# A change to a kernel

A Trainium2 kernel in Tile. Each change is traced through the code before it is run; then its result is given, and at the end why.

## The inputs

From the reference program:

~~~python
D_MODEL = 1024
BATCH = 1
SEQ = 512
DEPTH = 1
N_MEM = 256
RMS_EPS = 1e-6
GN_EPS = 1e-5
ATT_HEADS = 8
ATT_HEAD_DIM = 64
ATT_WIDTH = ATT_HEADS * ATT_HEAD_DIM
ROT_DIM = ATT_HEAD_DIM // 4
ROPE_THETA = 500000.0
DILATED_PATTERNS = ((128, 1), (512, 4), (2048, 16))
RET_HEADS = 4
RET_HEAD_DIM = 128
RET_WIDTH = RET_HEADS * RET_HEAD_DIM
RET_CHUNK = 128
RET_ROPE_THETA = 10000.0
MIX_WIDTH = ATT_WIDTH + RET_WIDTH
IN_PROJ_WIDTH = 3 * ATT_WIDTH + 4 * RET_WIDTH
XATT_HEADS = 4
XATT_HEAD_DIM = D_MODEL // XATT_HEADS
FFN_HIDDEN = -(-(8 * D_MODEL) // (3 * 256)) * 256
kernel_name = "hymba_dilated_retention_hybrid_layer"
_drawn_inputs = setup_inputs
def setup_inputs(seed: int = 0) -> dict:
    key = jax.random.key(seed)
    ks = jax.random.split(key, 20)
    def w(k, shape, fan_in):
        return jax.random.normal(k, shape, jnp.float32) * (fan_in ** -0.5)
    def gain(k, n):
        return 1.0 + 0.05 * jax.random.normal(k, (DEPTH, n), jnp.float32)
    return {
        "x": jax.random.normal(ks[0], (BATCH, SEQ, D_MODEL), jnp.float32),
        "mem": jax.random.normal(ks[1], (BATCH, N_MEM, D_MODEL), jnp.float32),
        "pre_mix_g": gain(ks[2], D_MODEL),
        "post_mix_g": gain(ks[3], D_MODEL),
        "w_in": w(ks[4], (DEPTH, D_MODEL, IN_PROJ_WIDTH), D_MODEL),
        "attn_gn_g": gain(ks[5], ATT_WIDTH),
        "ret_gn_g": gain(ks[6], RET_WIDTH),
        "w_out": w(ks[7], (DEPTH, MIX_WIDTH, D_MODEL), MIX_WIDTH),
        "pre_mem_g": gain(ks[8], D_MODEL),
        "post_mem_g": gain(ks[9], D_MODEL),
        "mem_norm_g": gain(ks[10], D_MODEL),
        "w_q_mem": w(ks[11], (DEPTH, D_MODEL, D_MODEL), D_MODEL),
        "w_kv_mem": w(ks[12], (DEPTH, D_MODEL, 2 * D_MODEL), D_MODEL),
        "w_o_mem": w(ks[13], (DEPTH, D_MODEL, D_MODEL), D_MODEL),
        "pre_ffn_g": gain(ks[14], D_MODEL),
        "post_ffn_g": gain(ks[15], D_MODEL),
        "w_gate_up": w(ks[16], (DEPTH, D_MODEL, 2 * FFN_HIDDEN), D_MODEL),
        "w_down": w(ks[17], (DEPTH, FFN_HIDDEN, D_MODEL), FFN_HIDDEN),
    }
def setup_inputs(seed=0):
    import zlib
    import numpy as np
    out = dict(_drawn_inputs(seed))
    spreads = {}
    factors = {'ret_gn_g': 2.731}
    for name, (base, spread) in spreads.items():
        noise = np.random.default_rng([zlib.crc32(name.encode()), seed]).standard_normal(out[name].shape)
        drawn = base * np.exp(spread * noise) if base else spread * noise
        out[name] = __import__('jax').numpy.asarray(drawn.astype(out[name].dtype))
    for name, factor in factors.items():
        out[name] = (out[name] * factor).astype(out[name].dtype)
    return out
~~~

## The kernel

This version passes the check below.

~~~python
import math
from contextlib import ExitStack
import numpy as np
import concourse.bass as bass
import concourse.tile as tile
from concourse import mybir
from concourse.masks import make_identity
from concourse._compat import with_exitstack
F32 = mybir.dt.float32
F32R = mybir.dt.float32r
BF16 = mybir.dt.bfloat16
I32 = mybir.dt.int32
AF = mybir.ActivationFunctionType
ALU = mybir.AluOpType
AX = mybir.AxisListType
P = 128
D = 1024
S = 512
NM = 256
KT = D // P
TB = S // P
AH, AD = 8, 64
RH, RD = 4, 128
ROT = 16
XH, XD = 4, 256
FF = 2816
FT = FF // P
EPS = 1e-6
GN_EPS = 1e-5
PATTERNS = ((128, 1), (512, 4), (2048, 16))
NEG = -1.0e30
@with_exitstack
def hybrid_layer(ctx, tc, t, out):
    nc = tc.nc
    cp = ctx.enter_context(tc.tile_pool(name="cp", bufs=1))
    up = ctx.enter_context(tc.tile_pool(name="up", bufs=21))
    rawp = ctx.enter_context(tc.tile_pool(name="rawp", bufs=2))
    wk = ctx.enter_context(tc.tile_pool(name="wk", bufs=4))
    sm = ctx.enter_context(tc.tile_pool(name="sm", bufs=4))
    psp = ctx.enter_context(tc.tile_pool(name="psp", bufs=8, space=bass.MemoryType.PSUM))
    cnt = [0]
    def uname(p):
        cnt[0] += 1
        return f"{p}{cnt[0]}"
    def bank(name):
        return psp.tile([P, 512], F32, tag="ps", name=uname(name))
    def unit(name, dt=F32):
        return up.tile([P, 2048], dt, tag="u", name=uname(name))
    def pair(name):
        return unit(name + "h", F32R), unit(name + "l", F32R)
    def work(name):
        return wk.tile([P, 512], F32, tag="w2k", name=uname(name))
    def row(name):
        return wk.tile([P, D], F32, tag="w4k", name=uname(name), bufs=2)
    def junk():
        return wk.tile([P, D], BF16, tag="junk", name=uname("junk"), bufs=1)
    def small(shape, name):
        big = math.prod(shape[1:]) > 8
        return sm.tile(shape, F32, tag="big" if big else "tiny", name=uname(name), bufs=2 if big else 32)
    def cut(pr, *idx):
        return pr[0][idx], pr[1][idx]
    def part(pr, c0, n):
        return pr[0][:, c0:c0 + n], pr[1][:, c0:c0 + n]
    def mm3(o, sta, mov, start, stop):
        (sh, sl), (mh, ml) = sta, mov
        nc.tensor.matmul(o, lhsT=sh, rhs=mh, start=start, stop=False)
        nc.tensor.matmul(o, lhsT=sh, rhs=ml, start=False, stop=False)
        nc.tensor.matmul(o, lhsT=sl, rhs=mh, start=False, stop=stop)
    def split(src, hi, lo, scale=None):
        if scale is None:
            nc.scalar.copy(hi, src)
            nc.vector.tensor_sub(lo, src, hi.bitcast(F32))
        else:
            nc.scalar.mul(hi, src, scale)
            nc.vector.scalar_tensor_tensor(lo, src, scale, hi.bitcast(F32), op0=ALU.mult, op1=ALU.subtract)
    chunks = [(name, i) for name, idx in (
        ("w_in", range(14)), ("w_kv", range(8)), ("w_out", (2, 3, 0, 1)), ("w_q", range(4)), ("w_o", range(4)),
        ("w_gu", range(FT)), ("w_dn", range(FT // 2))) for i in idx]
    loaded = {}
    def load(pieces=1, swap=False):
        key = chunks.pop(0)
        src = t[key[0]][key[1]]
        raw = rawp.tile([P, 2048], F32, tag="raw", name=uname("raw"))
        w = pair("w")
        n = 2048 // pieces
        for i in range(pieces):
            c = slice(i * n, (i + 1) * n)
            nc.sync.dma_start(raw[:, c], src[:, c])
        n = 2048 // max(2, pieces)
        for i in range(max(2, pieces)):
            c = slice(i * n, (i + 1) * n)
            if swap and i == 0:
                nc.vector.tensor_copy(w[0][:, c], raw[:, c])
                nc.vector.tensor_sub(w[1][:, c], raw[:, c], w[0][:, c].bitcast(F32))
            else:
                split(raw[:, c], w[0][:, c], w[1][:, c])
        loaded[key] = w
    def take(name, i, ahead=2):
        while (name, i) not in loaded:
            load()
        while chunks and len(loaded) - 1 < ahead:
            load()
        return loaded.pop((name, i))
    def ahead(name, i):
        while (name, i) in chunks:
            load()
    def rsqrt(v, n, name, e=None):
        e = e or nc.vector
        y = small([P, n], name + "y")
        w = small([P, n], name + "w")
        if n == 1:
            nv = small([P, 1], name + "n")
            e.tensor_scalar(y.bitcast(I32), v.bitcast(I32), -0.5, 1597463007.0, op0=ALU.mult, op1=ALU.add)
            e.tensor_scalar_mul(nv, v, -0.5)
            for _ in range(3):
                e.tensor_scalar(w, y, y, nv, op0=ALU.mult, op1=ALU.mult)
                e.tensor_scalar(y, w, 1.5, y, op0=ALU.add, op1=ALU.mult)
            return y
        nc.vector.tensor_scalar(y.bitcast(I32), v.bitcast(I32), -0.5, 1597463007.0, op0=ALU.mult, op1=ALU.add)
        for _ in range(3):
            nc.vector.tensor_mul(w, y, y)
            nc.vector.scalar_tensor_tensor(w, w, -0.5, v, op0=ALU.mult, op1=ALU.mult)
            nc.vector.scalar_tensor_tensor(y, w, 1.5, y, op0=ALU.add, op1=ALU.mult)
        return y
    def row_rstd(rows, n, width, name, eps=EPS, e=None):
        ss = small([P, n], name + "s")
        for i, r in enumerate(rows):
            nc.scalar.activation(junk()[:, :width], r, AF.Square, accum_out=ss[:, i:i + 1])
        v = small([P, n], name + "v")
        (e or nc.vector).tensor_scalar(v, ss, 1.0 / width, eps, op0=ALU.mult, op1=ALU.add)
        return rsqrt(v, n, name, e)
    def load_rows(name):
        x = [unit("x") for _ in range(2)]
        for i in range(2):
            nc.sync.dma_start(x[i].rearrange("p (b d) -> p b d", b=2),
                              t["x"][i * 256:(i + 1) * 256, :].rearrange("(b p) d -> p b d", p=P))
        return [x[b // 2][:, (b % 2) * D:(b % 2 + 1) * D] for b in range(TB)]
    def load_gain(name):
        g = wk.tile([P, D], F32, tag="g", name=uname("g"), bufs=2)
        src = t[name]
        nc.sync.dma_start(g, bass.AP(tensor=src.tensor, offset=src.offset, ap=[[0, P], [1, D]]))
        return g
    def bcast_row(col, n, dst):
        ps = bank("bc")
        for b in range(n):
            dg = wk.tile([P, P], F32, tag="diag", name=uname("diag"), bufs=1)
            nc.vector.tensor_scalar_mul(dg, ident, col[:, b:b + 1])
            nc.tensor.matmul(ps[:, b * P:(b + 1) * P], lhsT=ones, rhs=dg, start=True, stop=True)
        nc.vector.tensor_copy(dst, ps[:, :n * P])
    gT = cp.tile([P, 3, KT], F32, name="gT")
    nc.scalar.dma_start(gT, t["gT"])
    hT = [pair("hT") for _ in range(2)]
    def hx(k, c0, n):
        return part(hT[k // 4], (k % 4) * S + c0, n)
    def load_xT(k, between=None):
        raw = work("xraw")
        nc.sync.dma_start(raw, t["xT"][:, k, :])
        if between:
            between()
        split(raw, *hx(k, 0, S), gT[:, 0, k:k + 1])
    ident = cp.tile([P, P], F32, name="ident")
    ones = cp.tile([P, P], F32, name="ones")
    nc.gpsimd.memset(ones, 1.0)
    make_identity(nc, ident)
    nc.scalar.mul(junk()[:, :1], ones[:, :1], ones[:, :1])
    load_xT(0, lambda: load(4, True))
    load_xT(1)
    load_xT(2)
    load_xT(3)
    load(2)
    for k in range(4, KT):
        load_xT(k)
    load()
    x = load_rows("x")
    load()
    w_rqk = [take("w_in", i, 0) for i in range(4)]
    rope = unit("rope").rearrange("p (c s) -> p c s", c=4)
    nc.sync.dma_start(rope, t["rope"])
    warm = bank("warm")
    for _ in range(10):
        nc.tensor.matmul(warm[:, :P], lhsT=ones, rhs=ones, start=True, stop=True)
    rqT, rkT = unit("rqT"), unit("rkT")
    pss = [bank("rqk") for _ in range(8)]
    def rqk(f, k):
        w = w_rqk[k // 2]
        mm3(pss[f], part(w, (k % 2) * D + f * P, P), hx(k, 0, S), k == 0, k == KT - 1)
    for k in range(4):
        for f in range(8):
            rqk(f, k)
    ahead("w_in", 4)
    rstd0 = row_rstd(x, TB, D, "r0")
    rbc = None
    for f in range(8):
        for k in range(4, KT):
            rqk(f, k)
        ps = pss[f]
        if rbc is None:
            sc = work("sc")
            nc.scalar.copy(sc, ps)
            ps = sc
            pss[0] = None
            rbc = work("rbc")
            bcast_row(rstd0, TB, rbc)
            for i in range(4):
                nc.gpsimd.tensor_mul(rope[:, i, :], rope[:, i, :], rbc)
        dst = (rqT if f % 2 == 0 else rkT)[:, (f // 2) * S:(f // 2 + 1) * S]
        t1, t2 = work("t1"), work("t2")
        nc.vector.tensor_mul(t1, ps, rope[:, 0, :])
        nc.vector.tensor_mul(t2[0:64], ps[64:128], rope[64:128, 1, :])
        nc.vector.tensor_mul(t2[64:128], ps[0:64], rope[0:64, 1, :])
        nc.gpsimd.tensor_add(dst, t1, t2)
    w_rqk.clear()
    def tok_proj(c0, name, evict):
        ws = []
        def one(b):
            if b == 0:
                ws[:] = [take("w_in", c0, 1), take("w_in", c0 + 1, 2)]
            ps = bank(name)
            for k in range(KT):
                mm3(ps, hx(k, b * P, P), part(ws[k // 4], (k % 4) * 512, 512), k == 0, k == KT - 1)
            if b == TB - 1:
                ws.clear()
            evict(b, ps)
        return [lambda b=b: one(b) for b in range(TB)]
    rv, rg = unit("rv"), unit("rg")
    def evict_rv(b, ps):
        nc.scalar.mul(rv[:, b * 512:(b + 1) * 512], ps, rstd0[:, b:b + 1])
    def evict_rg(b, ps):
        nc.scalar.activation(rg[:, b * 512:(b + 1) * 512], ps, AF.Silu, scale=rstd0[:, b:b + 1])
    for f in tok_proj(4, "rv", evict_rv):
        f()
    rtab = unit("rtab")
    nc.sync.dma_start(rtab[:, :2 * 512], t["rtab"])
    decay, xi = (rtab[:, i * 512:(i + 1) * 512].rearrange("p (h s) -> p h s", h=RH) for i in range(2))
    zeta = cp.tile([P, RH], F32, name="zeta")
    nc.sync.dma_start(zeta, t["zeta"])
    lmask = cp.tile([P, S], F32, name="lmask")
    nc.sync.dma_start(lmask, t["lmask"])
    rgs = tok_proj(6, "rg", evict_rg)
    for f in rgs[:2]:
        f()
    yT = {}
    def yx(k, c0, n):
        return part(yT[k // 4], (k % 4) * S + c0, n)
    def y_transposed(src, k):
        if k // 4 not in yT:
            yT[k // 4] = pair("yT")
        ps = bank("yt")
        for b in range(TB):
            c = b * 512 + (k % 4) * P
            nc.tensor.transpose(ps[:, b * P:(b + 1) * P], src[:, c:c + P], ident)
        split(ps, *yx(k, 0, S), gT[:, 2, k:k + 1])
    off = [0, 512, 1024, 896]
    inn, key, state = {}, {}, {}
    def ret_inner(h):
        u = unit("ret")
        inn[h] = u
        ps, kt = bank("inn"), bank("kt")
        for c in range(TB):
            s0 = slice(h * S + c * P, h * S + (c + 1) * P)
            nc.tensor.matmul(ps[:, c * P:(c + 1) * P], lhsT=rkT[:, s0], rhs=rqT[:, s0], start=True, stop=True)
        for c in range(TB - 1):
            nc.tensor.transpose(kt[:, c * P:(c + 1) * P], rkT[:, h * S + c * P:h * S + (c + 1) * P], ident)
        nc.vector.tensor_mul(u[:, :512].rearrange("p (c s) -> p c s", c=TB), ps.rearrange("p (c s) -> p c s", c=TB),
                             decay[:, h, None, :].to_broadcast([P, TB, P]))
        nc.scalar.mul(u[:, 512:896], kt[:, :384], zeta[:, h:h + 1])
        nc.gpsimd.tensor_mul(u[:, 896:1280].rearrange("p (c s) -> p c s", c=TB - 1),
                             rqT[:, h * S + P:(h + 1) * S].rearrange("p (c s) -> p c s", c=TB - 1),
                             xi[:, h, None, :].to_broadcast([P, TB - 1, P]))
    def ret_state(h):
        u = inn[h]
        ps = bank("rs")
        for c in range(TB - 1):
            nc.tensor.matmul(ps[:, c * P:(c + 1) * P], lhsT=u[:, 512 + c * P:512 + (c + 1) * P],
                             rhs=rv[:, c * 512 + h * RD:c * 512 + (h + 1) * RD], start=True, stop=True)
        r = u[:, 1280:1664]
        nc.scalar.copy(r[:, :P], ps[:, :P])
        gamma = math.exp(P * math.log(1.0 - 2.0 ** (-5.0 - h)))
        for c in range(1, TB - 1):
            nc.vector.scalar_tensor_tensor(r[:, c * P:(c + 1) * P], r[:, (c - 1) * P:c * P], gamma,
                                           ps[:, c * P:(c + 1) * P], op0=ALU.mult, op1=ALU.add)
    def ret_outer(h):
        ro = bank("ro")
        u = inn.pop(h)
        st = small([P, TB, 6], "rst")
        mv = small([P, TB, 2], "rmv")
        for b in range(TB):
            o = ro[:, b * P:(b + 1) * P]
            nc.tensor.matmul(o, lhsT=u[:, b * P:(b + 1) * P], rhs=rv[:, b * 512 + h * RD:b * 512 + (h + 1) * RD],
                             start=True, stop=b == 0)
            if b:
                nc.tensor.matmul(o, lhsT=u[:, 896 + (b - 1) * P:896 + b * P], rhs=u[:, 1280 + (b - 1) * P:1280 + b * P],
                                 start=False, stop=True)
        for b in range(TB):
            nc.vector.bn_stats(st[:, b, :], ro[:, b * P:(b + 1) * P])
        for b in range(TB):
            nc.vector.bn_aggr(mv[:, b, :], st[:, b, :])
        v = small([P, TB], "rvv")
        nc.vector.tensor_scalar(v, mv[:, :, 1], GN_EPS, None, op0=ALU.add)
        rs = rsqrt(v, TB, "rr")
        z = work("rz")
        nb = small([P, TB], "rnb")
        nc.gpsimd.tensor_mul(nb, mv[:, :, 0], rs)
        nc.gpsimd.tensor_scalar_mul(nb, nb, -1.0)
        for b in range(TB):
            nc.scalar.activation(z[:, b * P:(b + 1) * P], ro[:, b * P:(b + 1) * P], AF.Identity,
                                 bias=nb[:, b:b + 1], scale=rs[:, b:b + 1])
        rgh = rg.rearrange("p (b h d) -> p b h d", b=TB, h=RH)[:, :, h, :]
        nc.gpsimd.tensor_mul(rgh, z.rearrange("p (b d) -> p b d", b=TB), rgh)
    def ret_out(h):
        y_transposed(rg, 4 + h)
    qk = [unit("qk", F32R) for _ in range(4)]
    kl = unit("kl", F32R)
    av = unit("av")
    ha, hb = slice(0, 64), slice(64, 128)
    def split_q(f, v):
        for i, (h, g) in enumerate(((ha, hb), (hb, ha))):
            o = qk[f][:, i * S:(i + 1) * S]
            nc.scalar.copy(o[h], v[h])
            nc.vector.tensor_sub(o[g], v[h], o[h].bitcast(F32))
    def split_k(f, v):
        for i, (h, g) in enumerate(((ha, hb), (hb, ha))):
            o = qk[f][:, (2 + i) * S:(3 + i) * S]
            nc.scalar.copy(o[h], v[h])
            nc.vector.tensor_sub(kl[h, f * S:(f + 1) * S], v[h], o[h].bitcast(F32))
            nc.scalar.copy(o[g], o[h].bitcast(F32))
    hr = ROT // 2
    swap = [*range(hr, ROT), *range(hr), *range(ROT, 32)]
    late = []
    def flush():
        while late:
            fn, f, v = late.pop()
            fn(f, v)
    def head_proj(c0, store, name):
        ws = {}
        def one(f):
            if f % 2 == 0:
                ws[0] = take("w_in", c0 + f // 2)
            w = ws[0]
            ps = bank(name)
            for k in range(KT):
                mm3(ps, part(w, k * 256 + (f % 2) * P, P), hx(k, 0, S), k == 0, k == KT - 1)
            t1, t2 = work("t1"), work("t2")
            nc.vector.tensor_mul(t1, ps, rope[:, 2, :])
            nc.vector.stream_shuffle(t2, ps, swap)
            e = nc.vector if f == 3 else nc.gpsimd
            e.tensor_mul(t2, t2, rope[:, 3, :])
            e.tensor_add(t1, t1, t2)
            flush()
            late.append((store, f, t1))
        return [lambda f=f: one(f) for f in range(4)]
    def evict_av(b, ps):
        nc.scalar.mul(av[:, b * 512:(b + 1) * 512], ps, rstd0[:, b:b + 1])
    scale = AD ** -0.5
    poff = [512 + 384, 1024, 512, 0]
    sbank = [(2, 0), (2, 256), (1, 0), (0, 0)]
    pts, pTs, oTb, lsum = {}, {}, {}, {}
    ya = unit("ya")
    def att_scores(h):
        pr, hh = h // 2, h % 2
        rows = slice(hh * 64, hh * 64 + 64)
        if hh == 0:
            lsum[pr] = small([P, TB, 2], "al")
        l = lsum[pr]
        pt = unit("p")
        mx = small([P, TB], "amx")
        nm = small([P, TB], "anm")
        bk = [bank("s") for _ in range(3)]
        for qb in (3, 2, 0, 1):
            n = (qb + 1) * P
            nn = max(n, 256)
            c = qk[pr][:, hh * S + qb * P:hh * S + (qb + 1) * P]
            ps = bk[sbank[qb][0]][:, sbank[qb][1]:sbank[qb][1] + nn]
            nc.tensor.matmul(ps, lhsT=c, rhs=qk[pr][:, (2 + hh) * S:(2 + hh) * S + nn], start=True, stop=False)
            nc.tensor.matmul(ps, lhsT=c[rows], rhs=kl[rows, pr * S:pr * S + nn], start=False, stop=True)
        for qb in (3, 2, 0, 1):
            n = (qb + 1) * P
            ps = bk[sbank[qb][0]][:, sbank[qb][1]:sbank[qb][1] + n]
            nc.vector.tensor_tensor_reduce(pt[:, poff[qb]:poff[qb] + n], ps, lmask[:, S - n:S], scale,
                                           -3.0e38, ALU.add, ALU.max, mx[:, qb:qb + 1])
        nc.vector.tensor_scalar_mul(nm, mx, -1.0)
        for qb in (3, 2, 0, 1):
            c = slice(poff[qb], poff[qb] + (qb + 1) * P)
            nc.scalar.activation(pt[:, c], pt[:, c], AF.Exp, bias=nm[:, qb:qb + 1], scale=1.0,
                                 accum_out=l[:, qb, hh:hh + 1])
        pts[h] = pt
    def att_transposes(h):
        pt = pts.pop(h)
        u = unit("pT")
        bk = [bank("ptr") for _ in range(3)]
        for kb in (0, 1, 3, 2):
            ps = bk[off[kb] // 512]
            for qb in range(kb, TB):
                o = off[kb] % 512 + (qb - kb) * P
                nc.tensor.transpose(ps[:, o:o + P], pt[:, poff[qb] + kb * P:poff[qb] + (kb + 1) * P], ident)
        nc.scalar.copy(u[:, 0:512], bk[0])
        nc.vector.tensor_copy(u[:, 512:1024], bk[1])
        nc.scalar.copy(u[:, 1024:1280], bk[2][:, :256])
        pTs[h] = u
    def att_values(h):
        pr, hh = h // 2, h % 2
        rows = slice(hh * 64, hh * 64 + 64)
        if hh == 0:
            oTb[pr] = bank("oT")
        u = pTs.pop(h)
        for kb in range(TB):
            nc.tensor.matmul(oTb[pr][rows, kb * P:S], lhsT=av[:, kb * 512 + h * AD:kb * 512 + (h + 1) * AD],
                             rhs=u[:, off[kb]:off[kb] + S - kb * P], start=kb == 0, stop=kb == TB - 1)
        if hh == 1:
            ot = work("ot")
            nc.scalar.copy(ot, oTb.pop(pr))
            oTb[pr] = ot
    def att_norm(pr):
        ot = oTb.pop(pr)
        l = lsum.pop(pr)
        ps = bank("otr")
        for b in range(TB):
            nc.tensor.transpose(ps[:, b * P:(b + 1) * P], ot[:, b * P:(b + 1) * P], ident)
        sq = work("sq")
        nc.scalar.activation(sq, ps, AF.Square)
        ss = small([P, TB, 2], "ass")
        nc.vector.tensor_reduce(ss, sq.rearrange("p (b h d) -> p b h d", b=TB, h=2), axis=AX.X, op=ALU.add)
        l2 = small([P, TB, 2], "al2")
        nc.vector.tensor_mul(l2, l, l)
        nc.vector.tensor_scalar_mul(l2, l2, EPS)
        v = small([P, TB * 2], "avv")
        nc.vector.scalar_tensor_tensor(v.rearrange("p (b h) -> p b h", b=TB), ss, 1.0 / AD, l2,
                                       op0=ALU.mult, op1=ALU.add)
        rs = rsqrt(v, TB * 2, "ar").rearrange("p (b h) -> p b h", b=TB)
        y = ya.rearrange("p (b q h d) -> p b q h d", b=TB, q=4, h=2)[:, :, pr]
        nc.vector.tensor_tensor(y,
                                ps.rearrange("p (b h d) -> p b h d", b=TB, h=2),
                                rs[:, :, :, None].to_broadcast([P, TB, 2, AD]), op=ALU.mult)
    def att_out(pr):
        y_transposed(ya, pr)
    mem = {}
    def mem_prepare():
        raw = rawp.tile([P, KT, NM], F32, tag="raw", name=uname("memTr"))
        nc.sync.dma_start(raw, t["memT"])
        m = pair("memT")
        for k in range(KT):
            split(raw[:, k, :], *part(m, k * NM, NM), gT[:, 1, k:k + 1])
        mem["T"] = m
        mem["k"], mem["v"] = pair("kT"), pair("vm")
    def mem_stats():
        mrow = rawp.tile([P, 2, D], F32, tag="raw", name=uname("mrow"))
        nc.sync.dma_start(mrow, t["mem"].rearrange("(b p) d -> p b d", p=P))
        mem["r"] = row_rstd([mrow[:, b, :] for b in range(2)], 2, D, "rm")
        mem["bc"] = cp.tile([P, NM], F32, name="mbc")
        bcast_row(mem["r"], 2, mem["bc"])
    def mem_keys(f):
        if f % 2 == 0:
            mem["w"] = take("w_kv", f // 2, 1)
        ps = bank("mk")
        for k in range(KT):
            mm3(ps[:, :NM], part(mem["w"], k * 256 + (f % 2) * P, P), part(mem["T"], k * NM, NM), k == 0, k == KT - 1)
        kf = work("kf")
        nc.vector.tensor_mul(kf[:, :NM], ps[:, :NM], mem["bc"])
        hi, lo = part(mem["k"], f * NM, NM)
        nc.scalar.copy(hi, kf[:, :NM])
        nc.gpsimd.tensor_sub(lo, kf[:, :NM], hi.bitcast(F32))
    def mem_values(c, b):
        if b == 0:
            mem["w"] = [take("w_kv", 4 + 2 * c + i, i) for i in range(2)]
        ps = bank("mv")
        for k in range(KT):
            mm3(ps, part(mem["T"], k * NM + b * P, P), part(mem["w"][k // 4], (k % 4) * 512, 512), k == 0, k == KT - 1)
        vf = work("vf")
        nc.scalar.mul(vf, ps, mem["r"][:, b:b + 1])
        hi, lo = part(mem["v"], b * D + c * 512, 512)
        nc.scalar.copy(hi, vf)
        nc.gpsimd.tensor_sub(lo, vf, hi.bitcast(F32))
    aq = head_proj(8, split_q, "aq")
    ak = head_proj(10, split_k, "ak")
    ret_inner(0)
    rgs[2]()
    ret_inner(1)
    ret_state(0)
    rgs[3]()
    mem_stats()
    rest = aq + ak
    for step in ((ret_outer, 0), None, (ret_state, 1), (ret_inner, 2), None, (ret_outer, 1), (ret_state, 2), None,
                 (ret_inner, 3), (ret_outer, 2), None, (ret_state, 3), None, (ret_outer, 3)):
        if step:
            step[0](step[1])
        else:
            rest.pop(0)()
    avs = tok_proj(12, "av", evict_av)
    for f in rest:
        f()
    avs[0]()
    flush()
    avs[1]()
    att_scores(0)
    avs[2]()
    att_scores(1)
    avs[3]()
    mem_prepare()
    fill = [lambda f=f: mem_keys(f) for f in range(8)] + [lambda c=c, b=b: mem_values(c, b) for c in range(2) for b in range(2)]
    def filler(n=1):
        for _ in range(n):
            if fill:
                fill.pop(0)()
    for i in range(AH):
        if i != 1:
            att_transposes(i)
        if i:
            filler()
        if i % 2 == 0 and i >= 2:
            att_norm(i // 2 - 1)
        if i + 2 < AH:
            att_scores(i + 2)
        if i == 0:
            att_transposes(1)
        if i % 3 == 2:
            filler()
        att_values(i)
    x = load_rows("x")
    g1 = load_gain("post_mix_g")
    ret_out(0)
    att_norm(3)
    ret_out(1)
    filler()
    ret_out(2)
    ret_out(3)
    for p in range(3):
        att_out(p)
    ahead("w_out", 2)
    filler(9)
    att_out(3)
    w_out = {c: take("w_out", c, 0) for c in (2, 3, 0, 1)}
    def residual(pss, b, g, e=None, cuts=((0, 512), (512, 512))):
        e = e or nc.vector
        ss = small([P, len(cuts)], "ps")
        z = row("z")
        v = small([P, 1], "pv")
        for i, (c0, n) in enumerate(cuts):
            c = slice(c0, c0 + n)
            ps = pss[c0 // 512][:, c0 % 512:c0 % 512 + n]
            nc.scalar.activation(junk()[:, :n], ps, AF.Square, accum_out=ss[:, i:i + 1])
            e.tensor_scalar(v, ss[:, i:i + 1], 1.0 / D, v if i else EPS, op0=ALU.mult, op1=ALU.add)
            nc.vector.tensor_mul(z[:, c], ps, g[:, c])
        rs = rsqrt(v, 1, "pr", e)
        for c0, n in cuts:
            c = slice(c0, c0 + n)
            nc.vector.scalar_tensor_tensor(x[b][:, c], z[:, c], rs, x[b][:, c], op0=ALU.mult, op1=ALU.add)
    def normed(b, g, e=None):
        rs = row_rstd([x[b]], 1, D, "nr", e=e)
        h = row("h")
        nc.vector.scalar_tensor_tensor(h, x[b], rs, g, op0=ALU.mult, op1=ALU.mult)
        return h
    def transposed(src, dst, nt, c0):
        for half in range(2):
            ps = bank("tp")
            for j in range(4):
                k = half * 4 + j
                nc.tensor.transpose(ps[:, j * P:(j + 1) * P], src[:, k * P:(k + 1) * P], ident)
            d = [a.rearrange("p (k s) -> p k s", s=nt)[:, half * 4:half * 4 + 4, c0:c0 + P] for a in dst(half)]
            split(ps.rearrange("p (k s) -> p k s", k=4), *d)
    order = (4, 5, 6, 7, 0, 1, 2, 3)
    def out_proj(bs, lhs, ws, ks, name, outer, mid=None):
        pss = {b: [bank(name) for _ in range(2)] for b in bs}
        def one(b, n, i):
            k = ks[i]
            mm3(pss[b][n], lhs(k, b), part(ws[k // 2], (k % 2) * D + n * 512, 512), i == 0, i == KT - 1)
        for c in range(outer):
            for b in bs:
                for n in range(2):
                    for i in (2 * c, 2 * c + 1):
                        one(b, n, i)
        for b in bs:
            for n in range(2):
                if mid and (b, n) == (bs[-1], 1 if len(bs) == 1 else 0):
                    mid()
                for i in range(2 * outer, KT):
                    one(b, n, i)
        return pss
    def y_lhs(k, b):
        return yx(k, b * P, P)
    g2 = load_gain("pre_mem_g")
    HT = 2
    h2 = {}
    def mix_half(hf, mid=None):
        bs = (2 * hf, 2 * hf + 1)
        pss = out_proj(bs, y_lhs, w_out, order, "o1", 2, mid)
        hs = []
        for b in bs:
            e = nc.gpsimd if b == 3 else nc.vector
            residual(pss[b], b, g1, e)
            hs.append(normed(b, g2, e))
        return hs
    def to_half(hs, hf, store):
        p = pair("hh")
        for i, h in enumerate(hs):
            transposed(h, lambda half: p, 256, i * P)
        store[hf] = p
    hs0 = mix_half(0)
    hs1 = mix_half(1, lambda: to_half(hs0, 0, h2))
    w_out.clear()
    wq = [take("w_q", c, 0) for c in range(4)]
    qT, pT, oT = {}, {}, {}
    def query(hf, f):
        if f == 0:
            qT[hf] = pair("qT")
        ps = bank("q")
        for k in range(KT):
            mm3(ps[:, :256], part(wq[f // 2], k * 256 + (f % 2) * P, P), part(h2[hf], k * 256, 256), k == 0, k == KT - 1)
        split(ps[:, :256], *part(qT[hf], f * 256, 256))
    xs = XD ** -0.5
    pms = {}
    def x_scores(b):
        hf, c0 = b // 2, (b % 2) * P
        pm = row("pm")
        l = small([P, XH], "xl")
        mx = small([P, XH], "xm")
        nm = small([P, XH], "xn")
        rl = small([P, XH], "xr")
        kT = mem["k"]
        for hp in range(2):
            ps = bank("xs")
            for h in (2 * hp, 2 * hp + 1):
                for d in range(2):
                    f = 2 * h + d
                    mm3(ps[:, (h % 2) * NM:(h % 2 + 1) * NM], part(qT[hf], f * 256 + c0, P), part(kT, f * NM, NM),
                        d == 0, d == 1)
            c = slice(2 * hp, 2 * hp + 2)
            nc.vector.tensor_reduce(mx[:, c], ps.rearrange("p (h m) -> p h m", h=2), axis=AX.X, op=ALU.max)
            nc.vector.tensor_scalar_mul(nm[:, c], mx[:, c], -xs)
            for h in (2 * hp, 2 * hp + 1):
                nc.scalar.activation(pm[:, h * NM:(h + 1) * NM], ps[:, (h % 2) * NM:(h % 2 + 1) * NM], AF.Exp,
                                     bias=nm[:, h:h + 1], scale=xs, accum_out=l[:, h:h + 1])
            nc.vector.reciprocal(rl[:, c], l[:, c])
            for h in (2 * hp, 2 * hp + 1):
                m = slice(h * NM, (h + 1) * NM)
                nc.vector.tensor_scalar_mul(pm[:, m], pm[:, m], rl[:, h:h + 1])
        pms[b] = pm
    def x_transposes(b):
        hf = b // 2
        if b % 2 == 0:
            pT[hf] = pair("xpT")
        transposed(pms.pop(b), lambda half: pT[hf], 256, (b % 2) * P)
    def x_values(hf):
        oT[hf] = pair("oTx")
        v = mem["v"]
        for f in range(8):
            h = f // 2
            ps = bank("xo")
            for m in range(2):
                mm3(ps[:, :256], part(v, m * D + f * P, P), part(pT[hf], (2 * h + m) * 256, 256), m == 0, m == 1)
            split(ps[:, :256], *part(oT[hf], f * 256, 256))
        del pT[hf]
    def o_lhs(k, b):
        return part(oT[b // 2], k * 256 + (b % 2) * P, P)
    for f in range(8):
        query(0, f)
    to_half(hs1, 1, h2)
    for f in range(4):
        query(1, f)
    x_scores(0)
    query(1, 4)
    query(1, 5)
    x_scores(1)
    query(1, 6)
    query(1, 7)
    h2.clear()
    wo = [take("w_o", c, 0) for c in range(4)]
    g3 = load_gain("post_mem_g")
    x_transposes(0)
    x_scores(2)
    x_transposes(1)
    x_scores(3)
    x_values(0)
    x_transposes(2)
    nat = tuple(range(KT))
    g4 = load_gain("pre_ffn_g")
    h3 = [pair("h3") for _ in range(2)]
    def mem_block(b, mid=None):
        residual(out_proj((b,), o_lhs, wo, nat, "o2", 0, mid)[b], b, g3, nc.gpsimd)
        return normed(b, g4, nc.gpsimd)
    def h3_block(h, b):
        transposed(h, lambda half: [a.rearrange("p (k s) -> p k s", k=4) for a in h3[half]], S, b * P)
    def to_h3(h, b):
        for half in range(2):
            ps = bank("tp")
            for j in range(4):
                k = half * 4 + j
                nc.tensor.transpose(ps[:, j * P:(j + 1) * P], h[:, k * P:(k + 1) * P], ident)
            d = [a.rearrange("p (k s) -> p k s", k=4)[:, :, b * P:(b + 1) * P] for a in h3[half]]
            split(ps.rearrange("p (k s) -> p k s", k=4), *d)
    h = mem_block(0, lambda: x_transposes(3))
    x_values(1)
    ha = mem_block(1)
    to_h3(h, 0)
    hb = mem_block(2)
    to_h3(ha, 1)
    hc = mem_block(3)
    af = []
    def gx(k, c0, n):
        return part(h3[k // 4], (k % 4) * S + c0, n)
    def gate_up(w, pg, pu, c0, n):
        for j, ps in enumerate((pg, pu)):
            for k in range(KT):
                mm3(ps[:, c0:c0 + n], part(w, k * 256 + j * P, P), gx(k, c0, n), k == 0, k == KT - 1)
    def swish(f, pg, pu):
        sg = work("sg")
        nc.scalar.activation(sg, pg, AF.Silu)
        if f % 4 == 0:
            af.append(unit("af"))
        nc.vector.tensor_mul(af[-1][:, (f % 4) * S:(f % 4 + 1) * S], sg, pu)
    first = []
    for f in range(2):
        w, pg, pu = take("w_gu", f), bank("g"), bank("u")
        gate_up(w, pg, pu, 0, 256)
        if f == 0:
            to_h3(hb, 2)
        first.append((w, pg, pu))
    to_h3(hc, 3)
    for f, (w, pg, pu) in enumerate(first):
        gate_up(w, pg, pu, 256, 256)
        swish(f, pg, pu)
    first.clear()
    for f in range(2, FT):
        w, pg, pu = take("w_gu", f), bank("g"), bank("u")
        gate_up(w, pg, pu, 0, S)
        swish(f, pg, pu)
    g5 = load_gain("post_ffn_g")
    aT = {}
    def split_a(i):
        hi, lo = pair("a")
        for j in range(min(4, FT - 4 * i)):
            c = slice(j * S, (j + 1) * S)
            nc.scalar.copy(hi[:, c], af[i][:, c])
            nc.gpsimd.tensor_sub(lo[:, c], af[i][:, c], hi[:, c].bitcast(F32))
        aT[i] = hi, lo
    pss = [[bank("dn") for _ in range(2)] for _ in range(TB)]
    NL = 4
    halves = ((0, 512), (512, 512))
    cuts = [halves] * TB
    def down(b, c0, n, k, w):
        mm3(pss[b][c0 // 512][:, c0 % 512:c0 % 512 + n], part(aT[k // 4], (k % 4) * S + b * P, P),
            part(w, (k % 2) * D + c0, n), k == 0, k == FT - 1)
    for c in range(FT // 2 - NL):
        if c % 2 == 0:
            split_a(c // 2)
        w = take("w_dn", c)
        for b in range(TB):
            for c0, n in cuts[b]:
                for k in (2 * c, 2 * c + 1):
                    down(b, c0, n, k, w)
    for i in range(len(af)):
        if i not in aT:
            split_a(i)
    ws = [take("w_dn", c, 0) for c in range(FT // 2 - NL, FT // 2)]
    for b in range(TB):
        for c0, n in cuts[b]:
            for k in range(FT - 2 * NL, FT):
                down(b, c0, n, k, ws[k // 2 - (FT // 2 - NL)])
        residual(pss[b], b, g5, cuts=cuts[b])
        for i, (c0, n) in enumerate(cuts[b]):
            (nc.sync, nc.scalar)[i % 2].dma_start(out[b * P:(b + 1) * P, c0:c0 + n], x[b][:, c0:c0 + n])
def _constants():
    f = np.float32
    pos = np.arange(S).astype(f)
    def table(dim, theta):
        inv = (f(theta) ** (-(np.arange(0, dim, 2).astype(f) / f(dim)))).astype(f)
        ang = pos[:, None] * inv[None, :]
        return np.cos(ang).astype(f), np.sin(ang).astype(f)
    rope = np.zeros((P, 4, S), f)
    cos, sin = table(RD, 10000.0)
    rope[:64, 0], rope[64:, 0] = cos.T, cos.T
    rope[:64, 1], rope[64:, 1] = sin.T, -sin.T
    cos, sin = table(ROT, 500000.0)
    rope[:, 2] = 1.0
    for r in (0, 64):
        rope[r:r + 8, 2], rope[r + 8:r + 16, 2] = cos.T, cos.T
        rope[r:r + 8, 3], rope[r + 8:r + 16, 3] = -sin.T, sin.T
    log_g = np.log(f(1.0) - f(2.0) ** (f(-5.0) - np.arange(RH, dtype=f))).astype(f)
    n = np.arange(P, dtype=f)
    rel = n[None, None, :] - n[:, None, None]
    decay = np.where(rel >= 0, np.exp(log_g[None, :, None] * np.maximum(rel, 0)), 0) * RD ** -0.5
    xi = np.broadcast_to(np.exp(log_g[:, None] * (n + 1)), (P, RH, P))
    rtab = np.concatenate([decay.reshape(P, -1), xi.reshape(P, -1)], axis=1)
    zeta = np.exp(log_g[None, :] * (P - 1 - n[:, None])) * RD ** -0.5
    d = np.arange(P)[:, None] + (S - P) - np.arange(S)[None, :]
    cnt = sum(((d >= 0) & (d <= w) & (d % r == 0)).astype(np.int64) for w, r in PATTERNS)
    lmask = np.where(cnt > 0, np.log(np.maximum(cnt, 1)) / AD ** -0.5, NEG)
    return {"rope": rope, "rtab": np.ascontiguousarray(rtab, f), "zeta": np.ascontiguousarray(zeta, f), "lmask": np.ascontiguousarray(lmask, f)}
def _layout(inp):
    a = {k: np.asarray(v) for k, v in inp.items()}
    def cols(w, c0):
        return w[:, c0:c0 + 256].reshape(KT, P, 256).transpose(1, 0, 2).reshape(P, 2048)
    def tiles(w, ca, cb):
        return np.concatenate([w[:, ca:ca + P].reshape(KT, P, P), w[:, cb:cb + P].reshape(KT, P, P)], axis=2) \
            .transpose(1, 0, 2).reshape(P, 2048)
    def wide(w, c0, half):
        return w[half * 512:(half + 1) * 512, c0:c0 + 512].reshape(4, P, 512).transpose(1, 0, 2).reshape(P, 2048)
    def rows(w):
        n = w.shape[0] // 256
        return w.reshape(n, 2, P, w.shape[1]).transpose(0, 2, 1, 3).reshape(n, P, 2048)
    wi = a["w_in"][0]
    rqk = np.concatenate([wi[:, c0 + h * P:c0 + (h + 1) * P] for h in range(RH) for c0 in (1536, 2048)], axis=1)
    w_in = list(rows(rqk))
    for c0 in (2560, 3072):
        w_in += [wide(wi, c0, 0), wide(wi, c0, 1)]
    for c0 in (0, 512):
        w_in += [cols(wi, c0), cols(wi, c0 + 256)]
    w_in += [wide(wi, 1024, 0), wide(wi, 1024, 1)]
    kv = a["w_kv_mem"][0]
    w_kv = [cols(kv, 256 * c) for c in range(4)]
    for c0 in (1024, 1536):
        w_kv += [wide(kv, c0, 0), wide(kv, c0, 1)]
    gu = a["w_gate_up"][0]
    w_gu = [tiles(gu, f * P, FF + f * P) for f in range(FT)]
    x = a["x"][0]
    mem = a["mem"][0]
    gT = np.stack([a["pre_mix_g"][0], a["mem_norm_g"][0],
                   np.concatenate([a["attn_gn_g"][0], a["ret_gn_g"][0]])])
    return {
        "x": x, "xT": x.T.reshape(KT, P, S).transpose(1, 0, 2),
        "mem": mem, "memT": mem.T.reshape(KT, P, NM).transpose(1, 0, 2),
        "gT": gT.reshape(3, KT, P).transpose(2, 0, 1),
        "w_in": np.stack(w_in), "w_kv": np.stack(w_kv), "w_out": rows(a["w_out"][0]),
        "w_q": np.stack([cols(a["w_q_mem"][0], 256 * c) for c in range(4)]), "w_o": rows(a["w_o_mem"][0]),
        "w_gu": np.stack(w_gu), "w_dn": rows(a["w_down"][0]),
        "post_mix_g": a["post_mix_g"], "pre_mem_g": a["pre_mem_g"], "post_mem_g": a["post_mem_g"],
        "pre_ffn_g": a["pre_ffn_g"], "post_ffn_g": a["post_ffn_g"],
    }
def kernel(**inputs):
    import concourse.bacc as _bacc
    import concourse.tile as _tile
    from concourse.bass_utils import run_bass_kernel_spmd as _run
    nc = _bacc.Bacc("TRN2", target_bir_lowering=False, num_devices=1, dynamic_dma_scratch_size=1024)
    arrays, aps = {}, {}
    for name, v in {**_layout(inputs), **_constants()}.items():
        v = np.ascontiguousarray(v)
        arrays[f"in_{name}"] = v
        aps[name] = nc.dram_tensor(f"in_{name}", v.shape, mybir.dt.from_np(v.dtype), kind="ExternalInput").ap()
    out = nc.dram_tensor("out_0", (S, D), F32, kind="ExternalOutput").ap()
    with _tile.TileContext(nc) as tc:
        hybrid_layer(tc, aps, out)
    r = _run(nc, [arrays], core_ids=[0])
    return r.results[0]["out_0"].reshape(1, S, D)
~~~

## The check

Each version is built for the chip and then run in the instruction-level simulator with its race detector on. The run must end, and the outputs must be finite and agree with the reference within bounds. A version can fail by a data race, a semaphore race, a deadlock, NaN or inf, wrong values, a read of memory that it has not written, or a refusal by the build. The simulator fills memory that was never written with NaN and refuses most reads of bytes that still belong to an earlier tile. Tile gives a tile its slot at its first write; tiles of one tag take their slots in the order in which the code first writes them, while other ready work may be reordered; a deadlock over slots is found when the kernel is built.

## Change 1, to the kernel above

~~~diff
--- before.py
+++ after.py
@@ -33,9 +33,9 @@
 def hybrid_layer(ctx, tc, t, out):
     nc = tc.nc
     cp = ctx.enter_context(tc.tile_pool(name="cp", bufs=1))
-    up = ctx.enter_context(tc.tile_pool(name="up", bufs=21))
+    up = ctx.enter_context(tc.tile_pool(name="up", bufs=22))
     rawp = ctx.enter_context(tc.tile_pool(name="rawp", bufs=2))
-    wk = ctx.enter_context(tc.tile_pool(name="wk", bufs=4))
+    wk = ctx.enter_context(tc.tile_pool(name="wk", bufs=6))
     sm = ctx.enter_context(tc.tile_pool(name="sm", bufs=4))
     psp = ctx.enter_context(tc.tile_pool(name="psp", bufs=8, space=bass.MemoryType.PSUM))
     cnt = [0]
@@ -77,9 +77,30 @@
         ("w_in", range(14)), ("w_kv", range(8)), ("w_out", (2, 3, 0, 1)), ("w_q", range(4)), ("w_o", range(4)),
         ("w_gu", range(FT)), ("w_dn", range(FT // 2))) for i in idx]
     loaded = {}
+    def load_blocks(src):
+        raw = rawp.tile([P, 2048], F32, tag="raw", name=uname("raw"))
+        nc.sync.dma_start(raw, src)
+        a11, a12, a22, a21 = (raw[:, i * 512:(i + 1) * 512] for i in range(4))
+        wa, wb = pair("wa"), pair("wb")
+        sums = unit("sums")
+        s1, s2, s3, s4 = (sums[:, i * 512:(i + 1) * 512] for i in range(4))
+        nc.gpsimd.tensor_add(s1, a21, a22)
+        split(raw[:, :1024], *part(wa, 0, 1024))
+        nc.gpsimd.tensor_sub(s2, s1, a11)
+        split(a22, *part(wa, 1024, 512))
+        nc.gpsimd.tensor_sub(s3, a11, a21)
+        split(s1, *part(wa, 1536, 512))
+        nc.gpsimd.tensor_sub(s4, a12, s2)
+        split(s2, *part(wb, 0, 512))
+        split(s3, *part(wb, 512, 512))
+        split(s4, *part(wb, 1024, 512))
+        return wa, wb
     def load(pieces=1, swap=False):
         key = chunks.pop(0)
         src = t[key[0]][key[1]]
+        if key[0] == "w_gu":
+            loaded[key] = load_blocks(src)
+            return
         raw = rawp.tile([P, 2048], F32, tag="raw", name=uname("raw"))
         w = pair("w")
         n = 2048 // pieces
@@ -135,11 +156,14 @@
             nc.sync.dma_start(x[i].rearrange("p (b d) -> p b d", b=2),
                               t["x"][i * 256:(i + 1) * 256, :].rearrange("(b p) d -> p b d", p=P))
         return [x[b // 2][:, (b % 2) * D:(b % 2 + 1) * D] for b in range(TB)]
-    def load_gain(name):
-        g = wk.tile([P, D], F32, tag="g", name=uname("g"), bufs=2)
-        src = t[name]
-        nc.sync.dma_start(g, bass.AP(tensor=src.tensor, offset=src.offset, ap=[[0, P], [1, D]]))
-        return g
+    def load_gains(*names):
+        u = unit("g")
+        out = []
+        for i, name in enumerate(names):
+            src = t[name]
+            out.append(u[:, i * D:(i + 1) * D])
+            nc.sync.dma_start(out[-1], bass.AP(tensor=src.tensor, offset=src.offset, ap=[[0, P], [1, D]]))
+        return out
     def bcast_row(col, n, dst):
         ps = bank("bc")
         for b in range(n):
@@ -516,7 +540,7 @@
             filler()
         att_values(i)
     x = load_rows("x")
-    g1 = load_gain("post_mix_g")
+    g1, g2 = load_gains("post_mix_g", "pre_mem_g")
     ret_out(0)
     att_norm(3)
     ret_out(1)
@@ -577,7 +601,6 @@
         return pss
     def y_lhs(k, b):
         return yx(k, b * P, P)
-    g2 = load_gain("pre_mem_g")
     HT = 2
     h2 = {}
     def mix_half(hf, mid=None):
@@ -664,7 +687,7 @@
     query(1, 7)
     h2.clear()
     wo = [take("w_o", c, 0) for c in range(4)]
-    g3 = load_gain("post_mem_g")
+    g3, g4 = load_gains("post_mem_g", "pre_ffn_g")
     x_transposes(0)
     x_scores(2)
     x_transposes(1)
@@ -672,58 +695,101 @@
     x_values(0)
     x_transposes(2)
     nat = tuple(range(KT))
-    g4 = load_gain("pre_ffn_g")
-    h3 = [pair("h3") for _ in range(2)]
+    bx, braw = {}, unit("braw").rearrange("p (i k s) -> p i k s", i=2, k=4)
+    def bview(name, c0):
+        if name not in bx:
+            bx[name] = unit("b" + name, F32R)
+        v = bx[name].rearrange("p (i k s) -> p i k s", i=2, k=4)
+        return v[:, 0, :, c0:c0 + P], v[:, 1, :, c0:c0 + P]
     def mem_block(b, mid=None):
-        residual(out_proj((b,), o_lhs, wo, nat, "o2", 0, mid)[b], b, g3, nc.gpsimd)
-        return normed(b, g4, nc.gpsimd)
-    def h3_block(h, b):
-        transposed(h, lambda half: [a.rearrange("p (k s) -> p k s", k=4) for a in h3[half]], S, b * P)
-    def to_h3(h, b):
+        e = nc.vector if b == TB - 1 else nc.gpsimd
+        residual(out_proj((b,), o_lhs, wo, nat, "o2", 0, mid)[b], b, g3, e)
+        return normed(b, g4, e)
+    def to_b(h, b):
+        c0 = (b % 2) * P
+        pv = []
         for half in range(2):
             ps = bank("tp")
             for j in range(4):
                 k = half * 4 + j
                 nc.tensor.transpose(ps[:, j * P:(j + 1) * P], h[:, k * P:(k + 1) * P], ident)
-            d = [a.rearrange("p (k s) -> p k s", k=4)[:, :, b * P:(b + 1) * P] for a in h3[half]]
-            split(ps.rearrange("p (k s) -> p k s", k=4), *d)
+            pv.append(ps.rearrange("p (k s) -> p k s", k=4))
+            if b < 2:
+                split(pv[half], *bview(("B11", "B21")[half], c0))
+                nc.scalar.copy(braw[:, half, :, c0:c0 + P], pv[half])
+        if b < 2:
+            return
+        tt = unit("t")
+        t1, t2, t3, t4 = (tt[:, i * 512:(i + 1) * 512].rearrange("p (k s) -> p k s", k=4) for i in range(4))
+        b12 = work("b12").rearrange("p (k s) -> p k s", k=4)
+        nc.vector.tensor_sub(t1, pv[0], braw[:, 0, :, c0:c0 + P])
+        nc.scalar.copy(b12, pv[0])
+        split(t1, *bview("T1", c0))
+        nc.vector.tensor_sub(t2, pv[1], t1)
+        nc.gpsimd.tensor_sub(t4, braw[:, 1, :, c0:c0 + P], t2)
+        split(t2, *bview("T2", c0))
+        nc.vector.tensor_sub(t3, pv[1], b12)
+        split(pv[1], *bview("B22", c0))
+        split(t3, *bview("T3", c0))
+        split(t4, *bview("T4", c0))
     h = mem_block(0, lambda: x_transposes(3))
     x_values(1)
     ha = mem_block(1)
-    to_h3(h, 0)
+    to_b(h, 0)
     hb = mem_block(2)
-    to_h3(ha, 1)
+    to_b(ha, 1)
     hc = mem_block(3)
     af = []
-    def gx(k, c0, n):
-        return part(h3[k // 4], (k % 4) * S + c0, n)
-    def gate_up(w, pg, pu, c0, n):
-        for j, ps in enumerate((pg, pu)):
-            for k in range(KT):
-                mm3(ps[:, c0:c0 + n], part(w, k * 256 + j * P, P), gx(k, c0, n), k == 0, k == KT - 1)
-    def swish(f, pg, pu):
-        sg = work("sg")
-        nc.scalar.activation(sg, pg, AF.Silu)
+    prods = {1: (0, 0, "B11"), 2: (0, 512, "B21"), 4: (0, 1024, "T4"), 5: (0, 1536, "T1"),
+             6: (1, 0, "T2"), 7: (1, 512, "T3"), 3: (1, 1024, "B22")}
+    H = S // 2
+    def product(i, w, ps):
+        u, c0, name = prods[i]
+        for k in range(4):
+            x_ = bx[name][:, k * H:(k + 1) * H], bx[name][:, 1024 + k * H:1024 + (k + 1) * H]
+            mm3(ps, part(w[u], c0 + k * P, P), x_, k == 0, k == 3)
+    ffn = {}
+    def ffn_first(f):
+        w, p = take("w_gu", f, 0), bank("p")
+        product(1, w, p[:, :H])
+        product(2, w, p[:, H:])
+        s1, c = work("s1"), work("c")
+        nc.scalar.copy(s1[:, :H], p[:, :H])
+        nc.vector.tensor_add(c[:, :H], s1[:, :H], p[:, H:])
+        ffn[f] = w, p, s1, c
+    def ffn_rest(f):
+        w, p, s1, c = ffn.pop(f)
+        q, r = bank("q2"), bank("r")
+        product(5, w, q[:, H:])
+        product(6, w, r[:, :H])
+        nc.vector.tensor_add(s1[:, H:], s1[:, :H], r[:, :H])
+        nc.vector.tensor_add(c[:, H:], s1[:, H:], q[:, H:])
+        product(7, w, r[:, H:])
+        nc.vector.tensor_add(s1[:, :H], s1[:, H:], r[:, H:])
+        product(4, w, q[:, :H])
+        u = work("u")
+        nc.vector.tensor_add(u.rearrange("p (i s) -> p i s", i=2), q.rearrange("p (i s) -> p i s", i=2),
+                             s1[:, None, :H].to_broadcast([P, 2, H]))
+        product(3, w, p[:, :H])
+        nc.vector.tensor_add(c[:, H:], c[:, H:], p[:, :H])
+        nc.scalar.activation(c, c, AF.Silu)
         if f % 4 == 0:
             af.append(unit("af"))
-        nc.vector.tensor_mul(af[-1][:, (f % 4) * S:(f % 4 + 1) * S], sg, pu)
-    first = []
-    for f in range(2):
-        w, pg, pu = take("w_gu", f), bank("g"), bank("u")
-        gate_up(w, pg, pu, 0, 256)
-        if f == 0:
-            to_h3(hb, 2)
-        first.append((w, pg, pu))
-    to_h3(hc, 3)
-    for f, (w, pg, pu) in enumerate(first):
-        gate_up(w, pg, pu, 256, 256)
-        swish(f, pg, pu)
-    first.clear()
-    for f in range(2, FT):
-        w, pg, pu = take("w_gu", f), bank("g"), bank("u")
-        gate_up(w, pg, pu, 0, S)
-        swish(f, pg, pu)
-    g5 = load_gain("post_ffn_g")
+        nc.vector.tensor_mul(af[-1][:, (f % 4) * S:(f % 4 + 1) * S], c, u)
+    ffn_first(0)
+    to_b(hb, 2)
+    ffn_first(1)
+    to_b(hc, 3)
+    for f in range(FT):
+        if f + 1 < FT:
+            ahead("w_gu", f + 1)
+        else:
+            ahead("w_dn", 1)
+        if f > 1:
+            ffn_first(f)
+        ffn_rest(f)
+    bx.clear()
+    g5, = load_gains("post_ffn_g")
     aT = {}
     def split_a(i):
         hi, lo = pair("a")
@@ -789,9 +855,9 @@
     a = {k: np.asarray(v) for k, v in inp.items()}
     def cols(w, c0):
         return w[:, c0:c0 + 256].reshape(KT, P, 256).transpose(1, 0, 2).reshape(P, 2048)
-    def tiles(w, ca, cb):
-        return np.concatenate([w[:, ca:ca + P].reshape(KT, P, P), w[:, cb:cb + P].reshape(KT, P, P)], axis=2) \
-            .transpose(1, 0, 2).reshape(P, 2048)
+    def blocks(w, ca, cb):
+        g, u = w[:, ca:ca + P].reshape(2, 4, P, P), w[:, cb:cb + P].reshape(2, 4, P, P)
+        return np.stack([g[0], g[1], u[1], u[0]]).reshape(16, P, P).transpose(1, 0, 2).reshape(P, 2048)
     def wide(w, c0, half):
         return w[half * 512:(half + 1) * 512, c0:c0 + 512].reshape(4, P, 512).transpose(1, 0, 2).reshape(P, 2048)
     def rows(w):
@@ -810,7 +876,7 @@
     for c0 in (1024, 1536):
         w_kv += [wide(kv, c0, 0), wide(kv, c0, 1)]
     gu = a["w_gate_up"][0]
-    w_gu = [tiles(gu, f * P, FF + f * P) for f in range(FT)]
+    w_gu = [blocks(gu, f * P, FF + f * P) for f in range(FT)]
     x = a["x"][0]
     mem = a["mem"][0]
     gT = np.stack([a["pre_mix_g"][0], a["mem_norm_g"][0],
~~~

### Trace

1. The diff in order.
   - Pools: `up` goes from 21 to 22 slots of 8 KiB, and `w2k` from 4 to 6 slots of 2 KiB.
   - `load_blocks` is added: per `w_gu` chunk, one raw, pairs `wa` and `wb`, and a unit `sums`.
   - `load_gains` puts gains in a `u` unit; tag `g` (2 × 4 KiB) goes.
   - `h3` is replaced by `braw` and seven `bx` units, filled by `to_b`.
   - `gate_up`/`swish` become `product`, `ffn_first` and `ffn_rest`, with banks `p`, `q2`, `r`.
   - On the host, `tiles` becomes `blocks`.

2. Space per partition in bytes: `up` 22·8192 = 180224; `rawp` 16384; `w2k` 12288; `w4k` 8192; `junk` 2048; `diag` 512; `sm` 32·32 + 2·96 = 1216; `cp` 96+512+512+32+2048+1024 = 4224. The sum is 225088. The Trainium skill's SBUF page gives 224 KiB active, 229376. The build passes `dynamic_dma_scratch_size=1024`, which leaves 228352 if that scratch is per partition. About 3 KiB remain, so it fits.

3. Is the algebra right? `blocks` stacks g[0], g[1], u[1], u[0], matching `a11, a12, a22, a21`. The sums are s1=a21+a22, s2=s1−a11, s3=a11−a21, s4=a12−s2. In `to_b`: t1=B12−B11, t2=B22−t1, t3=B22−B12, and `nc.gpsimd.tensor_sub(t4, braw[:, 1...], t2)` gives B21−t2, the negative of the usual T4. The usual form subtracts P4; here `u` adds `q[:, :H]`, so the sign cancels.
   - c low = P1+P2.
   - s1 high = P1+P6; c high = that + P5 + P3.
   - s1 low = P1+P6+P7; u = that + P4 and that + P5.

   These are the four Winograd blocks: gate on tokens 0–255 and 256–511, then up likewise.

4. Do the offsets agree? `wa` holds a11 at 0, a12 at 512, a22 at 1024, s1 at 1536; `wb` holds s2, s3, s4 at 0, 512, 1024. `prods` names exactly these: P2 is (0, 512), P4 (0, 1024), P3 (1, 1024). Columns 1536 on of `wb` are unwritten, but the largest read ends at 1024+512. `bview` lays out (i k s) with s=256; `product` reads `k*H` and `1024 + k*H`, the hi and lo halves.

5. Are all B bytes written before use? B11 and B21 take columns 0–127 from `to_b(h, 0)` and 128–255 from `to_b(ha, 1)`, both before `ffn_first(0)`. The T's and B22 come from b=2 (c0=0) and b=3 (c0=128), before the loop's `ffn_rest(0)`. `braw` is filled by b=0,1 at the same c0 values that b=2,3 read.

6. Operand legality. `t1` reads one PSUM operand and `braw`; `t3` reads `pv[1]` and SBUF `b12`; `u` reads `q` and broadcast `s1`. Each vector instruction has one PSUM input. In `load_blocks` and `to_b`, GpSimd touches only raw, `sums`, `braw` and `tt`, all SBUF. The matmul width is 256, as `query` already uses.

7. PSUM groups. P1 closes in `p[:, :H]` before P2 starts in `p[:, H:]`. P2's start clears the bank's written bits, but per the Trainium skill's PSUM page only bits are cleared, not data, and P1 adds nothing further. P3 later restarts `p[:, :H]`, after both halves were read into `s1` and `c`. In `q`, P5 ends before P4 starts; in `r`, P6 is read before P7. Tile orders same-bank accesses of different engines. Banks: two `tp` plus p0 and p1 around `to_b`, then p, q, r; at most 5 of 8.

8. Work slots: before the loop s1 and c for f=0 and f=1 are live, plus `b12`: 5 of 6. In `ffn_rest(0)` `u` joins four, again 5. Later trips hold three.

9. Units up to the FFN, in code order. At scores(1): hT 4, qk 4, kl, av, rg, w12/w13 and kv 0/1 8, pt 2 = 21. After `w_out` is taken: mem k/v 4, x 2, gains 1, yT 4, weights 8 = 19; the `hh` pair makes 21. Queries: k/v 4, x 2, wq 8, qT0 2, h2 2, qT1 2 = 20. `wo` phase: k/v 4, x 2, qT1 2, wo 8, g3/g4 1, pT 2 = 19. All fit 22.

10. Units in the FFN. x 2 and B 7 give 9; `braw` ends with `to_b(hc, 3)`. At f=1: w1 4, w2 4, sums 1, af 1: 19. At f=17: af 5, w17 4, then `ahead("w_gu", 18)` asks 5: 9+5+4+5 = 23, one over 22. Does this lock?

11. First-write order in `load_blocks(18)` is sums, wa hi, wa lo, wb hi, wb lo. Eighteen slots are held, so four succeed and wb lo waits. A release can come from w17, whose readers are `ffn_first(17)` and `ffn_rest(17)`. These need banks, work slots and `af[4]`, created at f=16; no unit behind wb lo in the tag's order. wb lo's vector subtract may be passed by other ready vector work, so P1–P7 of f=17 run and free four slots. No cycle.

12. At f=20 `af[5]` is first written after w21's tiles. Held: 9+5+4 = 18; wb lo of 21 waits, and P4 (last reader of w20's wa) and P3 need no `af`. They release, wb lo and then `af[5]` get slots. At f=21, `ahead("w_dn", 1)` asks 4 with 9+6+4 = 19 held; the last waits for w21, whose readers need no new unit. The wait closes provided the scheduler passes a parked instruction, which the stated reordering allows.

13. After the loop: x 2, af 6, g5 1, w_dn 0–1 4, `a` 2, one more pair 2 = 17. The down tail: aT3–5 6, weights 8, x and g5 3 = 17.

14. Weighing: data flow, signs, layouts and banks hold. The riskiest new access is the wb lo write of w18 and later chunks, with 23 units wanted of 22; `w, p, s1, c = ffn.pop(f)` and the products after it, none of which needs a later unit, let the older weights go. The forecast is a pass; the remaining risk is a slot deadlock there.

Verdict before the run: it passes the check (chance of passing: 77 in 100).

### Result

The version passed the check.

## Why change 1 passed

A near version deadlocked:

~~~text
DeadlockException: Deadlock detected!
Tile raw732_4619 (needed by I-4620, InstDMACopy from kernel.py::82) is waiting for a slot of tag 'raw' of pool 'rawp' (bufs=2); all of that tag's slots are held by raw703_4309, raw720_4497.
Tile bT4702_4306 (needed by I-4307, InstTensorCopy from kernel.py::71) is waiting for a slot of tag 'u' of pool 'up' (bufs=22); all of that tag's slots are held by bB11630_3962, bB21632_3971, bB22700_4300, bT1698_4291, bT2699_4296, bT3701_4303, braw582_3684, t696_4287, wah670_4177, wah677_4201, wah684_4225, wal671_4178, wal678_4202, wal685_4226, wbh672_4179, wbh679_4203, wbh686_4227, wbl673_4180, wbl680_4204, wbl687_4228, x364_2230, x365_2231.
[cut]
~~~

From that version to this one (the hunks that bear on the fault; 6 others are left out):

~~~diff
--- before.py
+++ after.py
@@ -743,36 +744,33 @@
              6: (1, 0, "T2"), 7: (1, 512, "T3"), 3: (1, 1024, "B22")}
     H = S // 2
-    def product(i, w, ps, start=True):
+    def product(i, w, ps):
         u, c0, name = prods[i]
         for k in range(4):
             x_ = bx[name][:, k * H:(k + 1) * H], bx[name][:, 1024 + k * H:1024 + (k + 1) * H]
-            mm3(ps, part(w[u], c0 + k * P, P), x_, start and k == 0, k == 3)
+            mm3(ps, part(w[u], c0 + k * P, P), x_, k == 0, k == 3)
     ffn = {}
     def ffn_first(f):
-        w, p, q = take("w_gu", f), bank("p"), bank("q2")
+        w, p = take("w_gu", f, 0), bank("p")
         product(1, w, p[:, :H])
+        product(2, w, p[:, H:])
         s1, c = work("s1"), work("c")
         nc.scalar.copy(s1[:, :H], p[:, :H])
-        ffn[f] = w, p, q, s1, c
-    def ffn_second(f):
-        w, p, q, s1, c = ffn[f]
-        product(2, w, q[:, :H])
-        nc.vector.tensor_add(c[:, :H], s1[:, :H], q[:, :H])
-    def ffn_mid(f):
-        w, p, q, s1, c = ffn[f]
+        nc.vector.tensor_add(c[:, :H], s1[:, :H], p[:, H:])
+        ffn[f] = w, p, s1, c
+    def ffn_rest(f):
+        w, p, s1, c = ffn.pop(f)
+        q, r = bank("q2"), bank("r")
         product(5, w, q[:, H:])
-        product(6, w, p[:, :H], False)
-        nc.scalar.copy(s1[:, H:], p[:, :H])
+        product(6, w, r[:, :H])
+        nc.vector.tensor_add(s1[:, H:], s1[:, :H], r[:, :H])
+        nc.vector.tensor_add(c[:, H:], s1[:, H:], q[:, H:])
+        product(7, w, r[:, H:])
+        nc.vector.tensor_add(s1[:, :H], s1[:, H:], r[:, H:])
         product(4, w, q[:, :H])
-        nc.vector.tensor_add(c[:, H:], s1[:, H:], q[:, H:])
-    def ffn_last(f):
-        w, p, q, s1, c = ffn.pop(f)
-        product(7, w, p[:, :H], False)
-        nc.scalar.copy(s1[:, :H], p[:, :H])
-        product(3, w, p[:, H:])
         u = work("u")
         nc.vector.tensor_add(u.rearrange("p (i s) -> p i s", i=2), q.rearrange("p (i s) -> p i s", i=2),
                              s1[:, None, :H].to_broadcast([P, 2, H]))
-        nc.vector.tensor_add(c[:, H:], c[:, H:], p[:, H:])
+        product(3, w, p[:, :H])
+        nc.vector.tensor_add(c[:, H:], c[:, H:], p[:, :H])
         nc.scalar.activation(c, c, AF.Silu)
         if f % 4 == 0:
@@ -780,18 +778,17 @@
         nc.vector.tensor_mul(af[-1][:, (f % 4) * S:(f % 4 + 1) * S], c, u)
     ffn_first(0)
-    ffn_second(0)
     to_b(hb, 2)
     ffn_first(1)
-    ffn_second(1)
     to_b(hc, 3)
     for f in range(FT):
+        if f + 1 < FT:
+            ahead("w_gu", f + 1)
+        else:
+            ahead("w_dn", 1)
         if f > 1:
-            ffn_second(f)
-        ffn_mid(f)
-        if 1 < f + 1 < FT and f + 1 not in ffn:
-            ffn_first(f + 1)
-        ffn_last(f)
+            ffn_first(f)
+        ffn_rest(f)
     bx.clear()
-    g5 = load_gain("post_ffn_g")
+    g5, = load_gains("post_ffn_g")
     aT = {}
     def split_a(i):
~~~

The near version stopped on the `u` tag while `to_b(hb, 2)` first wrote its T units. In the near version `ffn_first(0)` called `take("w_gu", f)` with the default `ahead=2`, so three chunks' weights were first written before `to_b`. The message's holders recount to 22: 12 weight units (`wah670`, `wah677`, `wah684` and their partners), `bB11`, `bB21`, `bB22`, `bT1`, `bT2`, `bT3`, `braw`, `t696` and two `x`. `bT4702` was the 23rd. None could go: `t696` is read by the T4 split, `braw` still by `to_b(hc, 3)`, and the weights by products needing T4 or the columns of T2 and T3 that `to_b(hc, 3)` writes; its second `t` is first written behind `bT4702` in the tag's order. The `raw` wait is likely the backlog of later chunk loads.

In this version `take("w_gu", f, 0)` loads one chunk, so T4 finds x 2, `braw`, `t`, w0 4, at most one `sums` and six B units: 14 or 15 held once `mem_block(3)` has run. `ahead("w_gu", f + 1)` runs only after both `to_b` calls. With w1 and its `sums`, `to_b(hc, 3)` needs 20, or 21 with a second `t`.

The rule comes from the message and Tile's slot order: with all of the tag's slots held, a first write waits until a holder has had its last use. The near version with only the `0` added is not run.

The trace in hindsight. Steps 10 to 12 decided it: 23 units wanted of 22 at f=17, with `wb` lo waiting on w17, whose readers need no later unit. The counts 19, 23, 18 and 17 recount.

The gap lies between steps 9 and 10. The stretch from `ffn_first(0)` to `to_b(hc, 3)` was not summed, and `take("w_gu", f, 0)` was not quoted; that is where the near version stopped. Step 12 rests on the scheduler passing a parked instruction. The pass settles that doubt and the scratch question of step 2 for the build; it says nothing about the chip.

To carry over. When new tiles share a tag with prefetched weights, count the slots held at each new tile's first write, including every chunk that the default `ahead` loads before it, and check that some holder's last reader needs neither that tile nor one behind it in the tag's order.
